# A change to a kernel

A Trainium2 kernel in Tile. Each change is traced through the code before it is run; then its result is given, and at the end why.

## The inputs

From the reference program:

~~~python
D_MODEL = 1024
BATCH = 1
SEQ = 1024
DEPTH = 1
SSD_D_INNER = 1024
SSD_HEAD_DIM = 64
SSD_HEADS = SSD_D_INNER // SSD_HEAD_DIM
SSD_GROUPS = 2
SSD_D_STATE = 128
SSD_CONV = 4
SSD_CHUNK = 128
SSD_CONV_DIM = SSD_D_INNER + 2 * SSD_GROUPS * SSD_D_STATE
SSD_NORM_EPS = 1e-5
DA_HEADS = 8
DA_HEAD_DIM = 64
DA_WIDTH = DA_HEADS * 2 * DA_HEAD_DIM
ROPE_THETA = 500000.0
ROPE_DIM = DA_HEAD_DIM // 4
Q_BLOCK = 128
SUBLN_EPS = 1e-5
D_FF = 2816
FFN_CONV = 3
N_BRANCH = 2
NORM_EPS = 1e-6
IN_SPLITS = (
    SSD_D_INNER,
    SSD_D_INNER + SSD_CONV_DIM,
    SSD_D_INNER + SSD_CONV_DIM + SSD_HEADS,
    SSD_D_INNER + SSD_CONV_DIM + SSD_HEADS + DA_WIDTH,
    SSD_D_INNER + SSD_CONV_DIM + SSD_HEADS + 2 * DA_WIDTH,
    SSD_D_INNER + SSD_CONV_DIM + SSD_HEADS + 3 * DA_WIDTH,
)
IN_WIDTH = SSD_D_INNER + SSD_CONV_DIM + SSD_HEADS + 3 * DA_WIDTH + N_BRANCH * D_MODEL
kernel_name = 'hybrid_ssd_diffattn_gated_convffn'
~~~

The reference program's inputs, by name, type and shape:

~~~text
x: float32 [1, 1024, 1024]
c: float32 [1, 1024]
w_ada: float32 [1, 1024, 6144]
b_ada: float32 [1, 6144]
pre_norm1_w: float32 [1, 1024]
w_in: float32 [1, 1024, 7696]
conv_ssd_w: float32 [1, 4, 1536]
conv_ssd_b: float32 [1, 1536]
dt_bias: float32 [1, 16]
a_log: float32 [1, 16]
d_skip: float32 [1, 16]
ssd_norm_w: float32 [1, 1024]
w_ssd_o: float32 [1, 1024, 1024]
lambda_q1: float32 [1, 64]
lambda_k1: float32 [1, 64]
lambda_q2: float32 [1, 64]
lambda_k2: float32 [1, 64]
subln_w: float32 [1, 128]
w_attn_o: float32 [1, 1024, 1024]
w_out: float32 [1, 1024, 1024]
post_norm1_w: float32 [1, 1024]
pre_norm2_w: float32 [1, 1024]
w_up: float32 [1, 1024, 5632]
conv_ffn_w: float32 [1, 3, 5632]
conv_ffn_b: float32 [1, 5632]
w_down: float32 [1, 2816, 1024]
post_norm2_w: float32 [1, 1024]
~~~

## The kernel

This version passes the check below. Parts that the changes do not touch are left out, as marked.

~~~python
import math
from collections import deque
from contextlib import ExitStack
import numpy as np
import concourse.bass as bass
import concourse.tile as tile
from concourse import mybir
from concourse._compat import with_exitstack
F32 = mybir.dt.float32
F32R = mybir.dt.float32r
AF = mybir.ActivationFunctionType
ALU = mybir.AluOpType
AX = mybir.AxisListType
P = 128
D = 1024
S = 1024
HALF = 512
KD = D // P
# ... lines 19 to 25 stand in the diff
NVEC = 269
R_DTB, R_AL, R_DS, R_LAM = 0, 16, 32, 48
NROW = 48 + 256
class Slots:
    def __init__(self, pool, n):
        self.pool = pool
        self.free_list = list(range(n))
        self.of = {}
    def get(self, name, dtype=F32, shape=(P, D)):
        k = self.free_list.pop(0)
        t = self.pool.tile(list(shape), dtype, tag=f"s{k}", name=name, bufs=1)
        self.of[id(t)] = (k, t)
        return t
    def take(self, old, *args):
        self.put(old)
        return self.get_last(*args)
    def get_last(self, *args):
        self.free_list.insert(0, self.free_list.pop())
        return self.get(*args)
    def put(self, *tiles):
        for t in tiles:
            k, _ = self.of.pop(id(t))
            self.free_list.append(k)
@with_exitstack
def kernel_body(ctx: ExitStack, tc: tile.TileContext, a: dict, out: bass.AP, dbg=None):
    nc = tc.nc
    V, A, G, T, SP = nc.vector, nc.scalar, nc.gpsimd, nc.tensor, nc.sync
    cp = ctx.enter_context(tc.tile_pool(name="cp", bufs=1))
    wp = ctx.enter_context(tc.tile_pool(name="wp", bufs=1))
    sp = ctx.enter_context(tc.tile_pool(name="sp", bufs=1))
    pp = ctx.enter_context(tc.tile_pool(name="pp", bufs=1, space=bass.MemoryType.PSUM))
    dp = ctx.enter_context(tc.tile_pool(name="dp", bufs=1, space=bass.MemoryType.DRAM))
    SL = Slots(sp, NSLOT)
    def const(name, shape, dtype=F32):
        return cp.tile(shape, dtype, tag=name, name=name)
# ... lines 61 to 64 left out
    def ps_wa(name):
        return pp.tile([P, HALF], F32, tag="wa", name=name, bufs=2)
    def ps_wb(name):
        return pp.tile([P, HALF], F32, tag="wb", name=name, bufs=1)
    def ps_wc(name):
        return pp.tile([P, HALF], F32, tag="wc", name=name, bufs=1)
    def split(hi, lo, raw):
        A.activation(hi, raw, AF.Copy)
        V.tensor_tensor(lo, raw, hi.bitcast(F32), op=ALU.subtract)
    def load_block(ap, name):
        raw = wp.tile([P, KD, P], F32, tag="wraw", name=f"{name}_raw", bufs=3)
        SP.dma_start(raw.rearrange("p k c -> p (k c)"), ap)
        hi = wp.tile([P, KD, P], F32R, tag="whi", name=f"{name}_hi", bufs=4)
        lo = wp.tile([P, KD, P], F32R, tag="wlo", name=f"{name}_lo", bufs=4)
        split(hi, lo, raw)
        return hi, lo
    def load_moving(src, k0, nk, c0, w, name):
        raw = wp.tile([P, nk, w], F32, tag="wraw", name=f"{name}_raw", bufs=3)
        SP.dma_start(raw, src[k0 * P : (k0 + nk) * P, c0 : c0 + w].rearrange("(k p) c -> p k c", p=P))
        hi = wp.tile([P, nk, w], F32R, tag="whi", name=f"{name}_hi", bufs=4)
        lo = wp.tile([P, nk, w], F32R, tag="wlo", name=f"{name}_lo", bufs=4)
        split(hi, lo, raw)
        return hi, lo
    def mm3(ps, pairs):
        n = len(pairs)
        for i, ((lh, ll), (rh, rl)) in enumerate(pairs):
            T.matmul(ps, lh, rh, start=(i == 0), stop=False)
            T.matmul(ps, lh, rl, start=False, stop=False)
            T.matmul(ps, ll, rh, start=False, stop=(i == n - 1))
    def block_half(ps, w, x, half):
        mm3(ps, [((w[0][:, k, :], w[1][:, k, :]), (x[k][half][:, 0, :], x[k][half][:, 1, :])) for k in range(KD)])
    def new_hl(name):
        return SL.get(name, F32R, (P, 2, HALF))
# ... lines 98 to 109 stand in the diff
    V.memset(nhalf, -0.5)
    def rstd_of(dst, ss, mean_scale, eps):
        V.tensor_scalar(dst, ss, mean_scale, eps, op0=ALU.mult, op1=ALU.add)
# ... lines 113 to 315 stand in the diff
    yd = [dp.tile([P, D], F32, tag=f"yd{i}", name=f"yd{i}") for i in range(8)]
    gsd = [dp.tile([P, S], F32, tag=f"gsd{j}", name=f"gsd{j}") for j in range(8)]
    gad = [dp.tile([P, S], F32, tag=f"gad{j}", name=f"gad{j}") for j in range(8)]
    msd = [dp.tile([P, S], F32, tag=f"msd{j}", name=f"msd{j}") for j in range(8)]
    atd = [dp.tile([P, S], F32, tag=f"atd{j}", name=f"atd{j}") for j in range(8)]
    x1d = [dp.tile([P, D], F32, tag=f"x1d{i}", name=f"x1d{i}") for i in range(8)]
# ... lines 322 to 329 left out
    rowd = [dp.tile([1, D], F32, tag=f"rowd{i}", name=f"rowd{i}") for i in range(4)]
    xcd = dp.tile([P, 8, KD, P], F32, tag="xcd", name="xcd")
    h12d = [dp.tile([P, S], F32, tag=f"h12d{k}", name=f"h12d{k}") for k in range(KH)]
    def store_qk(kind, b, hi, lo):
        hi, lo = hi.bitcast(F32), lo.bitcast(F32)
# ... lines 335 to 342 left out
                pieces.append((m, 16 + d0, r, n))
                r += n
        for m, d0, r, n in pieces:
            if kind == "w_q":
                SP.dma_start(qd[m][d0 : d0 + n, :], hi[r : r + n, :])
                SP.dma_start(qd[m][64 + d0 : 64 + d0 + n, :], lo[r : r + n, :])
# ... lines 349 to 355 stand in the diff
    thirds = ((0, 346), (346, 346), (692, 348))
    z_raw, wz = [], []
    def fetch_z(c0, wdt, kp):
        raw = zraw[:, :, :wdt] if kp == 3 else wp.tile([P, 2, wdt], F32, tag="wraw", name=f"wz{c0}_{kp}_raw", bufs=3)
        SP.dma_start(raw, a["w_zdt"][2 * kp * P : (2 * kp + 2) * P, c0 : c0 + wdt].rearrange("(k p) c -> p k c", p=P))
        return raw
    def split_z(c0, wdt, kp, raw):
        hi = wp.tile([P, 2, wdt], F32R, tag="whi", name=f"wz{c0}_{kp}_hi", bufs=4)
        lo = wp.tile([P, 2, wdt], F32R, tag="wlo", name=f"wz{c0}_{kp}_lo", bufs=4)
        split(hi, lo, raw)
# ... lines 366 to 368 left out
    def x_load():
        if not x_loads:
            return
        n, m = x_loads.pop(0)
        kind, i, j = pairs[m]
        src = {"gs": ("w_gate", "w_gate"), "xbc": ("w_xbc", "w_xbc"), "qk": ("w_q", "w_k")}[kind]["fv".index(n)]
        t = xw[n, m] = wp.tile([P, 2, KH, P], F32, tag="wraw", name=f"xw{n}{m}", bufs=3)
        SP.dma_start(t.rearrange("p h k c -> p (h k c)"), a[src][(i, j)["fv".index(n)]])
    def x_left(m, p):
# ... lines 378 to 380 left out
        if n == "t4":
            return xw["v", m][:, 1]
        i, j = {"t2": (0, 0), "t1": (0, 1), "t3": (1, 0), "b22": (1, 1)}[n]
        return sab[i][:, j]
    def x_split(m, p):
        i = 7 * m + p
        t = xhl[m, p] = wp.tile([P, 2, KH, P], F32R, tag=("whi", "wlo")[i % 2], name=f"xw{m}_{order[p][0]}", bufs=4)
        A.activation(t[:, 0], x_left(m, p), AF.Copy)
        V.tensor_tensor(t[:, 1], x_left(m, p), t[:, 0].bitcast(F32), op=ALU.subtract)
    def x_sum(m, i):
        if m >= len(pairs):
            return
        (a11, a12), (a21, a22) = [[xw[n, m][:, h] for h in range(2)] for n in "fv"]
        (s2, s1), (s3, s4) = [[t[:, h] for h in range(2)] for t in sab]
        o, x_, y_, op = ((s1, a21, a22, ALU.add), (s2, s1, a11, ALU.subtract), (s3, a11, a21, ALU.subtract), (s4, a12, s2, ALU.subtract))[i]
        V.tensor_tensor(o, x_, y_, op=op)
    def x_ahead(m, p):
        m, p = m + p // 7, p % 7
        if m < len(pairs):
            x_split(m, p)
            if p in (4, 6):
                x_load()
    def x_mms(m, p):
# ... lines 404 to 406 left out
        for k in range(KH):
            wh, wl = t[:, 0, k, :], t[:, 1, k, :]
            xh_, xl_ = HX[n][k][:, 0, :], HX[n][k][:, 1, :]
# ... lines 410 to 414 left out
    def ada_load():
        nonlocal n_ald
        if n_ald < 32:
            r, k = divmod(n_ald, KD)
            ada_of[n_ald] = adas[n_ald % len(adas)]
            SP.dma_start(ada_of[n_ald], a["w_ada"][k * P : (k + 1) * P, r * D : (r + 1) * D])
            n_ald += 1
    def ada_sum(load=True):
        nonlocal n_ada
        r, k = divmod(n_ada, KD)
        acc, src = accr[r % 2], ada_of.pop(n_ada)
        n_ada += 1
        if k == 0:
            V.tensor_scalar(acc, src, scl[:, 0:1], None, op0=ALU.mult)
        else:
            V.scalar_tensor_tensor(acc, src, scl[:, k : k + 1], acc, op0=ALU.mult, op1=ALU.add)
# ... lines 431 to 434 left out
    def post(m, step):
# ... lines 436 to 438 left out
        if kind == "gs":
            if step % 4 == 0:
                A.activation(c_, c_, AF.Tanh, scale=0.5)
                SP.dma_start(gsd[b], c_)
        elif kind == "qk":
            w_ = ("w_q", "w_k")[n]
            if step % 4 == 0:
                hi = u_of[m, n] = SL.get(f"xqh{n}", F32R)
                A.activation(hi, c_, AF.Copy, scale=qscale[w_])
            elif step % 4 == 1:
                hi, lo = u_of[m, n], SL.get(f"xql{n}", F32R)
                V.scalar_tensor_tensor(lo, c_, qscale[w_], hi.bitcast(F32), op0=ALU.mult, op1=ALU.subtract)
                store_qk(w_, b, hi, lo)
                SL.put(hi, lo)
        else:
            cw = vec[:, V_CW + 4 * b : V_CW + 4 * b + 4]
            d = step % 4 + 1
            if d == 1:
                u_of[m, n] = SL.get(f"xbcT{b}")
                A.activation(u_of[m, n], c_, AF.Identity, scale=cw[:, 3:4], bias=vec[:, V_CB + b : V_CB + b + 1])
# ... lines 459 to 461 left out
            else:
                A.activation(u, u, AF.Silu)
                if b < 8:
                    SP.dma_start(xcd[:, :, b, :], u.rearrange("p (c t) -> p c t", t=P))
                    SL.put(u)
                else:
# ... lines 468 to 557 stand in the diff
        pmx = singles.enter_context(tc.tile_pool(name="pmx", bufs=1, space=bass.MemoryType.PSUM))
        def ps_x(i, name):
            return pmx.tile([P, HALF], F32, tag=f"x{i}", name=name, bufs=1)
        for m, (kind, *_) in enumerate(pairs):
            last = m == len(pairs) - 1
            cg, cv = cgv[m % 2]
            x_, z_ = (0, 2) if m % 2 else (1, 3)
            bank = xbank[m] = {"X": ps_x(x_, f"xx{m}"), "Z": ps_x(z_, f"xz{m}")}
# ... lines 566 to 571 left out
            for p in range(7):
                if p == 3:
                    bank["Y"] = ps_wa(f"xy{m}")
                x_mms(m, p)
                if p == 0:
                    if m > 0:
                        x_sum(m, 3)
                    x_ahead(m, 3)
                    if m > 0:
                        A.copy(cgv[(m - 1) % 2][1][:, :HALF], xbank[m - 1]["X"])
                elif p == 1:
                    A.copy(ev_[:, 0, :], bank["X"])
                    if m > 0:
                        x_sum(m, 2)
                    x_ahead(m, 4)
                elif p == 2:
                    V.tensor_tensor(cg[:, :HALF], bank["Z"], ev_[:, 0, :], op=ALU.add)
                    x_ahead(m, 5)
                elif p == 3:
                    A.copy(ev_[:, 1, :], bank["X"])
                    x_ahead(m, 6)
                elif p == 4:
                    A.copy(ev_[:, 0, :], bank["Y"])
                    x_ahead(m, 7)
                elif p == 5:
                    V.tensor_tensor(cv[:, HALF:], bank["X"], ev_[:, 0, :], op=ALU.add)
                    x_sum(m + 1, 0)
                    x_ahead(m, 8)
                else:
                    V.tensor_tensor(cg[:, HALF:], bank["Y"], ev_[:, 1, :], op=ALU.add)
                    x_sum(m + 1, 1)
# ... lines 603 to 609 left out
                if last:
                    SL.put(*HX[order[p][0]]) if order[p][0][0] == "t" else None
                    if p == 4:
                        for k in range(KH):
                            hT[k][1] = new_hl(f"b12_{k}")
                            SP.dma_start(hT[k][1].rearrange("p h t -> p (h t)").bitcast(F32), h12d[k])
# ... lines 616 to 620 left out
                    for _ in range(max(0, p - 4)):
                        wz.append(split_z(*thirds[0], len(wz), z_raw.pop(0)))
        m = len(pairs) - 1
        A.copy(cgv[m % 2][1][:, :HALF], xbank[m]["X"])
# ... lines 625 to 631 left out
    def down_sums(k):
        (b11, b12), (b21, b22) = [(t[:, 0, :], t[:, 1, :]) for t in wdr[k % 2]]
        t1, t2, t3, t4 = wds[0][:, 0, :], wds[0][:, 1, :], wds[1][:, 0, :], wds[1][:, 1, :]
        V.tensor_tensor(t1, b12, b11, op=ALU.subtract)
        yield
        V.tensor_tensor(t2, b22, t1, op=ALU.subtract)
        SP.dma_start(wtd["12"][:, k, :, :], wds[0])
        yield
        V.tensor_tensor(t3, b22, b12, op=ALU.subtract)
        yield
        V.tensor_tensor(t4, b21, t2, op=ALU.subtract)
# ... lines 643 to 659 left out
    aexp = const("aexp", [P, NH])
    CH = 8 * NH
    f = lambda t: t.rearrange("p c h -> p (c h)")
    def decays_a():
        t0 = f(sp0_)
        t1 = sp1_
        x_ = f(dtr)
# ... lines 667 to 670 left out
        V.tensor_scalar(t1, t0, 2.0, None, op0=ALU.add)
# ... lines 672 to 674 left out
        V.tensor_tensor(t0, t0, t1, op=ALU.mult)
        yield
        V.tensor_tensor(t1, t0, t0, op=ALU.mult)
# ... lines 678 to 686 left out
        V.tensor_tensor(dtf, dtf, t0, op=ALU.mult)
        yield
        V.scalar_tensor_tensor(dtf, x_, 0.0, dtf, op0=ALU.max, op1=ALU.add)
# ... lines 690 to 707 left out
    def decays_c():
        at_ = SL.get("acs", F32R)
        V.memset(acT.bitcast(F32), 0.0)
        for half in range(2):
            pt = ps_wa(f"acT_ps{half}")
# ... lines 713 to 717 left out
    def decays_d():
        src = acd.rearrange("(n h) (c l) -> n c h l", n=2, l=P)
# ... lines 720 to 731 left out
    def ada_row(r):
        g, acc = r + 2, accr[r % 2]
        br, nr = brow[0:1, :], nrow[0:1, :]
        for half in range(2):
# ... lines 736 to 745 left out
    with tc.manual_schedule(engines={EN.PE, EN.DVE, EN.Activation, EN.SP}):
# ... lines 747 to 805 left out
    vev = SL.get("vev", F32, (P, 2, HALF))
    SL.put(hi_t)
    GW = HALF
# ... lines 809 to 825 left out
        for _ in range(min(n, len(bg))):
# ... lines 827 to 834 left out
        raw = wp.tile([P, 2, HALF], F32, tag="wraw", name=f"wv{vh}_{kp}_raw", bufs=3)
        SP.dma_start(raw, a["w_v"][2 * kp * P : (2 * kp + 2) * P, vh * HALF : (vh + 1) * HALF].rearrange("(k p) c -> p k c", p=P))
        return raw
    def split_v(vh, kp, raw):
        hi = wp.tile([P, 2, HALF], F32R, tag="whi", name=f"wv{vh}_{kp}_hi", bufs=4)
        lo = wp.tile([P, 2, HALF], F32R, tag="wlo", name=f"wv{vh}_{kp}_lo", bufs=4)
# ... lines 841 to 843 left out
        def low(k):
            return lambda: V.tensor_tensor(lo[:, k], raw[:, k], hi[:, k].bitcast(F32), op=ALU.subtract)
# ... lines 846 to 885 left out
        for _ in range(n):
# ... lines 887 to 892 left out
    def chunk_in(u):
        c, g, tok, hs, gs, y = at_(u)
# ... lines 895 to 897 left out
        px, pc = pm[:, 0, :], pm[:, 1, :]
# ... lines 899 to 911 left out
    def chunk_decay(u):
        c, g, tok, hs, gs, y = at_(u)
# ... lines 914 to 922 left out
    def chunk_mask(u, b4):
        c, g, tok, hs, gs, y = at_(u)
        mv = M[g][:, 4 * b4 : 4 * b4 + 4, :]
        V.tensor_tensor(mv, mv, cbm[:, g : g + 1, :].broadcast_to([P, 4, P]), op=ALU.mult)
    def chunk_out(u, mask):
        c, g, tok, hs, gs, y = at_(u)
# ... lines 929 to 933 left out
        py = ps_wb(f"py{c}_{g}")
# ... lines 935 to 942 left out
    def chunk_state(u):
        c, g, tok, hs, gs, y = at_(u)
# ... lines 945 to 953 left out
    def chunk_norm(c):
        y = yt[c % 2]
        def square():
            for g in range(2):
                gs = slice(g * GW, (g + 1) * GW)
# ... lines 959 to 961 left out
        def scale():
            for g in range(2):
                gs = slice(g * GW, (g + 1) * GW)
# ... lines 965 to 985 left out
            seq_w[n] = wp.tile([P, KD, P], F32, tag="wraw", name=f"{kind}{b}_raw", bufs=3)
# ... lines 987 to 991 left out
    with tc.manual_schedule(engines={EN.PE, EN.DVE, EN.Activation, EN.SP}):
# ... lines 993 to 1004 left out
        V.reduce_sum(lams, lamt, axis=AX.X)
# ... lines 1006 to 1051 left out
        for dst, src in ((khi_, khd), (klo_, kld)):
# ... lines 1053 to 1060 left out
        ps = (ps_wa, ps_wb, ps_wa, ps_wc)[n_turn % 4](f"ytr{k}_{half}")
# ... lines 1062 to 1067 left out
    hi, lo = [SL.get(f"th{n}", F32R) for n in ("hi", "lo")]
# ... lines 1069 to 1074 left out
            seq_w[n] = [wp.tile([P, KD, P], F32R, tag=f"w{x_}", name=f"{seq[n][0]}{seq[n][1]}_{x_}", bufs=4) for x_ in ("hi", "lo")]
# ... lines 1076 to 1079 left out
        G.tensor_tensor(qf, qf, ropc, op=ALU.mult)
        V.tensor_tensor(sw, sw, rops, op=ALU.mult)
        V.tensor_tensor(qf, qf, sw, op=ALU.add)
        split(hi, lo, qf)
    turns = [((0, 1), (2, 3, 4)), ((5, 6, 7), ())] * 2
    with tc.manual_schedule(engines={EN.PE, EN.DVE, EN.Activation, EN.SP}):
# ... lines 1086 to 1145 left out
    blocks = [(kind, b) for b in (3, 4, 5) for kind in ("w_q", "w_k")] + [("ga", 0)]
# ... lines 1147 to 1153 left out
            raws[n] = wp.tile([P, KD, P], F32, tag="wraw", name=f"{kind}{j}_raw", bufs=3)
            SP.dma_start(raws[n].rearrange("p k c -> p (k c)"), a["w_gate"][8 + j] if kind == "ga" else a[kind][j])
    def split_later(n):
# ... lines 1157 to 1160 left out
        hi = wp.tile([P, KD, P], F32R, tag="whi", name=f"{kind}{j}_hi", bufs=4)
        lo = wp.tile([P, KD, P], F32R, tag="wlo", name=f"{kind}{j}_lo", bufs=4)
        splits[n] = hi, lo
        def part(k0):
            return lambda: V.tensor_tensor(lo[:, k0 : k0 + 4], raw[:, k0 : k0 + 4], hi[:, k0 : k0 + 4].bitcast(F32), op=ALU.subtract)
# ... lines 1166 to 1202 left out
    def load_heads(j):
        b = j % 2
        last = 2 + ((j + 1) * 96 - 1) // P
# ... lines 1206 to 1215 left out
        for _ in range(n):
# ... lines 1217 to 1269 left out
        at = aTs[0][:, (k0 // 4 + i) % 2]
# ... lines 1271 to 1275 left out
    def values(t, k0, at, nk):
        j, i = items[t]
        grp, qi = divmod(i, 4)
        if qi == 0 and k0 == 0:
            po_of[j, grp] = ps_wc(f"o{j}_{grp}").rearrange("p (q d) -> p q d", d=P)
        for k in range(nk):
            kt = k0 + k
            T.matmul(po_of[j, grp][:, qi, :], at[:, k, :], vt[j % 2][:, kt, :], start=(kt == 0), stop=(kt == i))
# ... lines 1284 to 1308 left out
        A.activation(oe, ptr, AF.Copy, scale=subw)
# ... lines 1310 to 1332 left out
            raw_ao[j] = wp.tile([P, KD, P], F32, tag="wraw", name=f"wao{j}_raw", bufs=3)
# ... lines 1334 to 1336 left out
            hi, lo = w_ao[j] = [wp.tile([P, KD, P], F32R, tag=f"w{n}", name=f"wao{j}_{n}", bufs=4) for n in ("hi", "lo")]
# ... lines 1338 to 1342 left out
    done = 0
    with tc.manual_schedule(engines={EN.PE, EN.DVE, EN.Activation, EN.Pool}):
        for _ in range(NFIRST - 6):
# ... lines 1346 to 1480 left out
    pm = ctx.enter_context(tc.tile_pool(name="pm", bufs=1, space=bass.MemoryType.PSUM))
# ... lines 1482 to 1493 left out
        for _ in range(n):
# ... lines 1495 to 1498 left out
            t = wt[kind, m] = wp.tile([P, 2, KH, P], F32, tag="wraw", name=f"wu{kind}{m}", bufs=3)
# ... lines 1500 to 1534 left out
    def w_sum(m, i):
# ... lines 1536 to 1539 left out
        o, x_, y_, op = ((s1, a21, a22, ALU.add), (s2, s1, a11, ALU.subtract), (s3, a11, a21, ALU.subtract), (s4, a12, s2, ALU.subtract))[i]
        V.tensor_tensor(o, x_, y_, op=op)
# ... lines 1542 to 1567 left out
        V.tensor_tensor(g_, g_, uv, op=ALU.mult)
# ... lines 1569 to 1574 left out
    def up_gsum(m, i):
# ... lines 1576 to 1578 left out
        o, x_, y_, op = ((s1, l21, l22, ALU.add), (s2, s1, l11, ALU.subtract), (s3, l11, l21, ALU.subtract), (s4, l12, s2, ALU.subtract))[i]
        V.tensor_tensor(o, x_, y_, op=op)
# ... lines 1581 to 1595 left out
        half, q = divmod(i, 4)
# ... lines 1597 to 1622 left out
        V.tensor_scalar(x1, tm, r_, None, op0=ALU.mult)
    part = lambda t, k: t[k // 2][:, k % 2, :]
    col = lambda k: dict(scale=a2c[:, k : k + 1], bias=sh2c[:, k : k + 1])
    def first_half(k):
        ps = ps_wa(f"h2tr{k}_0")
# ... lines 1628 to 1631 left out
        hr = part((hb1, hb2)[k // KH], kk)
# ... lines 1633 to 1639 left out
        ps = [ps_wa(f"h2tr{k}_1") if k % 2 == 0 else ps_wb(f"h2tr{k}_1"), ps_wa(f"h2tr{k + KH}_1") if k % 2 == 0 else ps_wc(f"h2tr{k + KH}_1")]
# ... lines 1641 to 1646 left out
    def low(n, k, src):
        V.tensor_tensor(HB[n][k][:, 1, :], part(src, k), HB[n][k][:, 0, :].bitcast(F32), op=ALU.subtract)
# ... lines 1649 to 1655 left out
        V.tensor_tensor(part(tbs, k), part(c22, k), part(r1s, k), op=ALU.subtract)
        high("t2", k, tbs)
    ev_of = lambda m, i: evs[m % 2][:, i, :]
    with tc.manual_schedule(engines={EN.PE, EN.DVE, EN.Activation, EN.Pool}):
        k0, k1 = range(KH), range(KH, KD)
        units = list(range(KD))
# ... lines 1662 to 1841 left out
        def left_part(p, kp):
# ... lines 1843 to 1852 left out
            src = gld[n] if n[0] == "a" else gld["s12" if n in ("s1", "s2") else "s34"][:, :, 1 - int(n[1]) % 2, :]
# ... lines 1854 to 1861 left out
            raw = wp.tile([P, 2, HALF], F32, tag="wraw", name=f"wd{n}_{kp}_raw", bufs=3)
# ... lines 1863 to 1899 left out
        for n, x_ in enumerate(early):
            convs[2 + (n + 3) // 7, (n + 3) % 7] = x_
        for m in range(2, NPAIR):
# ... lines 1903 to 1906 left out
            for p in range(2 if m == 2 else 0, 7):
# ... lines 1908 to 1940 left out
                for f_, *x_ in todo:
                    f_(*x_)
                if m == NPAIR - 1:
# ... lines 1944 to 1949 left out
                    elif p == 5:
                        wd[0] = right_part(0, 0)
        SL.put(*hls)
        dbank = {"X": [ps_wa("dx0"), ps_wa("dx1"), ps_wb("dx2"), ps_wc("dx3")], "Y": [ps_m(i, f"dy{i}") for i in range(4)]}
        m = NPAIR - 1
        A.copy(cgv[m % 2][1][:, :HALF], banks[m]["X"])
        rest = [[(up_conv, m, i)] for i in range(4)] + [[(up_conv, m, 4), (up_gsum, m, 0)], [(up_gsum, m, i) for i in range(1, 4)]]
        for kp in range(KP):
            for q in range(4):
# ... lines 1959 to 1961 left out
                elif q == 1 and kp + 2 < KP:
                    left_part(0, kp + 2)
                elif q == 2:
                    if kp < KP - 1:
                        left_part(1, kp)
                    for f_, *x_ in rest[kp]:
                        f_(*x_)
# ... lines 1969 to 1974 left out
    ssf = const("ssf", [P, 8, 2])
    rsf = const("rsf", [P, 8])
    SP.dma_start(g2r, rowd[3].broadcast_to([P, D]))
    def finish(i, ch, src, junk):
        csl = slice(ch * HALF, (ch + 1) * HALF)
        o = fo[i][:, csl]
        A.activation(junk, src, AF.Square, accum_out=ssf[:, i, ch : ch + 1])
        V.tensor_tensor(o, src, g2r[:, csl], op=ALU.mult)
    def write_out(i):
        r_ = rsf[:, i : i + 1]
        V.tensor_tensor(r_, ssf[:, i, 0:1], ssf[:, i, 1:2], op=ALU.add)
        rstd_of(r_, r_, 1.0 / D, 1e-6)
# ... lines 1987 to 1989 left out
    for p, (ln, rn, bk) in enumerate(downs):
        bank = dbank[bk]
        last = p == len(downs) - 1
        if p > 0:
            wd = {}
            n_k = KP - 3 if last else KP
# ... lines 1996 to 2001 left out
        for q in range(4):
            if rn == "b11" or rn == "t2":
                A.copy(e_of(0, q), bank[q])
            elif rn == "b21":
# ... lines 2006 to 2008 left out
            elif rn == "t1":
                A.copy(e_of(1, q), bank[q])
            elif rn == "t3":
                V.tensor_tensor(fo[4 + q][:, HALF:], bank[q], e_of(1, q), op=ALU.add)
                finish(4 + q, 1, fo[4 + q][:, HALF:], e_of(1, q))
            elif rn == "b22":
# ... lines 2015 to 2021 left out
def host_arrays(i):
    f = lambda n: np.ascontiguousarray(i[n])[0]
    blocks = lambda w: np.ascontiguousarray(
        w.reshape(8, 128, -1, 128).transpose(2, 1, 0, 3).reshape(w.shape[1] // 128, 128, 1024)
    )
    cols = lambda v: v.reshape(-1, 128).T
    w_in = f("w_in")
    z, xbc, dtc, q, k, v, gates = np.split(w_in, [1024, 2560, 2576, 3600, 4624, 5648], axis=1)
    heads = np.arange(1024).reshape(16, 64)
    rot_first = np.concatenate([heads[:, :16].ravel(), heads[:, 16:].ravel()])
    b_ada = f("b_ada")
    taps = lambda w: w.reshape(w.shape[0], -1, 128).transpose(2, 1, 0).reshape(128, -1)
    vec = np.concatenate(
        [cols(b_ada[:1024]), cols(b_ada[1024:2048]), cols(f("pre_norm1_w")), taps(f("conv_ssd_w")), cols(f("conv_ssd_b")),
         cols(f("ssd_norm_w")), cols(f("subln_w")), taps(f("conv_ffn_w")), cols(f("conv_ffn_b"))], axis=1)
    rows = np.concatenate([f("dt_bias"), f("a_log"), f("d_skip"), f("lambda_q1"), f("lambda_k1"), f("lambda_q2"), f("lambda_k2")])[None]
    norms = np.stack([f("post_norm1_w"), f("pre_norm2_w"), f("pre_norm2_w"), f("post_norm2_w")])
    s = np.arange(128)
    inv = np.power(np.float64(500000.0), -np.arange(0, 16, 2) / 16.0).astype(np.float32)
    ang = (np.arange(1024, dtype=np.float32)[:, None] * inv[None, :]).astype(np.float64)
    cs, sn = np.cos(ang).astype(np.float32).T, np.sin(ang).astype(np.float32).T
    ropc = np.tile(np.concatenate([cs, cs]), (8, 1))
    rops = np.tile(np.concatenate([-sn, sn]), (8, 1))
    return {
# ... lines 2046 to 2054 stand in the diff
        "norms": norms,
        "w_xbc": blocks(xbc),
        "w_zdt": np.ascontiguousarray(np.concatenate([dtc, z], axis=1)),
        "w_q": blocks(q[:, rot_first]),
        "w_k": blocks(k[:, rot_first]),
        "w_v": np.ascontiguousarray(v),
        "w_gate": blocks(gates),
        "w_ssd_o": blocks(f("w_ssd_o")),
        "w_attn_o": blocks(f("w_attn_o")),
        "w_out": f("w_out"),
        "w_up": blocks(f("w_up")),
        "w_down": f("w_down"),
        "ident": np.eye(128, dtype=np.float32),
        "tri": (s[:, None] <= s[None, :]).astype(np.float32),
        "maskneg": np.where(s[None, :] <= s[:, None], np.float32(0), np.float32(NEG)).astype(np.float32),
        "sel": ((s[:, None] // 32 == np.arange(16)[None, :] % 2) & (s[:, None] % 8 == np.arange(16)[None, :] // 2) & (s[:, None] % 32 < 16)).astype(np.float32),
# ... lines 2071 to 2073 left out
def kernel(**inputs):
# ... lines 2075 to 2083 left out
    return r.results[0]["out_0_dram"].reshape(1, 1024, 1024)
~~~

## The check

Each version is built for the chip and then run in the instruction-level simulator with its race detector on. The run must end, and the outputs must be finite and agree with the reference within bounds. A version can fail by a data race, a semaphore race, a deadlock, NaN or inf, wrong values, a read of memory that it has not written, or a refusal by the build. The simulator fills memory that was never written with NaN and refuses most reads of bytes that still belong to an earlier tile. Tile gives a tile its slot at its first write; tiles of one tag take their slots in the order in which the code first writes them, while other ready work may be reordered; a deadlock over slots is found when the kernel is built.

## Change 1, to the kernel above

~~~diff
--- before.py
+++ after.py
@@ -19,7 +19,7 @@
 NH = 16
 NFF = 22
 NSLOT = 43
-WARM = 44
+WARM1, WARM2, WARM3 = 8, 24, 8
 LAM_INIT = 0.8 - 0.6 * math.exp(-0.3 * 0)
 NEG = -1.0e30
 V_B1S, V_B1C, V_PN1, V_CW, V_CB, V_SN, V_SUB, V_FW, V_FB = 0, 8, 16, 24, 72, 84, 92, 93, 225
@@ -98,12 +98,16 @@
     def dump(name, ap):
         if dbg is not None and name in dbg:
             SP.dma_start(dbg[name], ap)
+    xts = [SL.get(f"xt{i}") for i in range(8)]
+    def load_x(i):
+        SP.dma_start(xts[i], a["x"][i * P : (i + 1) * P, :])
+    load_x(0)
     cT = const("cT", [P, KD])
     SP.dma_start(cT, a["cT"])
     ident = const("ident", [P, P])
     SP.dma_start(ident, a["ident"])
+    load_x(1)
     vec = const("vec", [P, NVEC])
-    SP.dma_start(vec, a["vec"])
     ones = const("ones", [P, P])
     V.memset(ones, 1.0)
     nhalf = const("nhalf", [P, 8])
@@ -113,203 +117,110 @@
         G.tensor_tensor(dst, dst, nhalf[:, : dst.shape[-1]], op=ALU.pow)
     scl = const("scl", [P, KD])
     A.activation(scl, cT, AF.Silu)
-    scl2 = const("scl2", [P, KD, 2])
-    V.tensor_copy(scl2, scl[:, :, None].broadcast_to([P, KD, 2]))
     hT = [[new_hl(f"hT{k}_{h}") for h in range(2)] for k in range(KD)]
     ss1 = const("ss1", [P, 8])
     rs1 = const("rs1", [P, 8])
-    xts = [SL.get(f"xt{i}") for i in range(8)]
-    junk = SL.get("junk0")
-    adat = [SL.get(f"adat{i}", F32, (P, 4, 2, P)) for i in range(6)]
-    acc0 = [SL.get(f"acc0_{i}", F32, (P, 2, 2, P)) for i in range(2)]
     diag = SL.get("diag", F32, (P, 8, P))
+    crow = SL.get("crow")
+    adat = [[SL.get(f"ada{s}{n}") for n in "ac"] for s in range(3)]
+    rrow = SL.get("rrow", F32, (P, 2, HALF))
+    raw3 = SL.get("wf3_raw", F32, (P, KD, P))
     KH = KD // 2
     hr = [[[SL.get(f"hr{r}{h}{i}", F32, (P, 2, HALF)) for i in range(2)] for h in range(2)] for r in range(2)]
+    junk_a = hr[1][1][0].rearrange("p k t -> p (k t)")
+    junk_v = hr[1][1][1].rearrange("p k t -> p (k t)")
     sh1 = const("sh1", [P, KD])
     a1 = const("a1", [P, KD])
-    def load_x(i):
-        SP.dma_start(xts[i], a["x"][i * P : (i + 1) * P, :])
-    def square_x(i):
-        A.activation(junk, xts[i], AF.Square, accum_out=ss1[:, i : i + 1])
-    def rstd_x(i):
-        rstd_of(rs1[:, i : i + 2], ss1[:, i : i + 2], 1.0 / D, 1e-6)
+    b1c1 = const("b1c1", [P, KD])
+    def load_mod(j, n):
+        SP.dma_start(adat[j % 3][n], a["w_ada1"][j, n])
+    xT = {}
+    def load_xT(k):
+        xT[k] = SL.take(xts[k - 1], f"xT{k}")
+        SP.dma_start(xT[k], a["xT"][k])
+    def square_act(i):
+        A.activation(junk_a, xts[i], AF.Square, accum_out=ss1[:, i : i + 1])
+    def dot(out, in0, in1, junk):
+        V.tensor_tensor_reduce(out=junk, in0=in0, in1=in1, scale=1.0, scalar=0.0, op0=ALU.mult, op1=ALU.add, accum_out=out)
+    def square_dve(i):
+        dot(ss1[:, i : i + 1], xts[i], xts[i], junk_v)
+    def rstd_x(half):
+        rstd_of(rs1[:, 4 * half : 4 * half + 4], ss1[:, 4 * half : 4 * half + 4], 1.0 / D, 1e-6)
     def diag_x(i):
         V.tensor_scalar(diag[:, i, :], ident, rs1[:, i : i + 1], None, op0=ALU.mult)
-    def wada(j, k):
-        return adat[(2 * j + k // 4) % 6][:, k % 4]
-    def load_mod(j):
-        for b in range(2):
-            SP.dma_start(adat[(2 * j + b) % 6].rearrange("p k g c -> p (k g c)"), a["w_ada1"][2 * j + b])
-    mps = {}
-    n_b = 0
-    def next_bank(name):
-        nonlocal n_b
-        n_b += 1
-        return (ps_wb, ps_wc)[n_b % 2](name)
-    def mod_pe(j):
-        mps[j] = next_bank(f"mod{j}")
-        for g in range(2):
-            for k in range(KD):
-                T.matmul(mps[j][:, 2 * g : 2 * g + 2], wada(j, k)[:, g, :], scl2[:, k, :], start=(k == 0), stop=(k == KD - 1))
-    def mod_sum(j, k):
-        acc = acc0[j % 2][:, k % 2]
-        if k < 2:
-            V.tensor_scalar(acc, wada(j, k), scl[:, k : k + 1], None, op0=ALU.mult)
-        else:
-            V.scalar_tensor_tensor(acc, wada(j, k), scl[:, k : k + 1], acc, op0=ALU.mult, op1=ALU.add)
-        if k == KD - 1:
-            V.tensor_tensor(acc0[j % 2][:, 0], acc0[j % 2][:, 0], acc, op=ALU.add)
-    def mod_cols(j):
-        mps[j] = next_bank(f"mod{j}")
-        for g in range(2):
-            T.matmul(mps[j][:, 2 * g : 2 * g + 2], acc0[j % 2][:, 0, g, :], ones[:, 0:2], start=True, stop=True)
+    def mod_dot(j, n):
+        t = adat[j % 3][n]
+        dot((sh1, a1)[n][:, j : j + 1], t, crow, t)
     def mod_end(j):
-        mp = mps[j]
-        V.tensor_tensor(sh1[:, j : j + 1], mp[:, 0:1], vec[:, V_B1S + j : V_B1S + j + 1], op=ALU.add)
-        V.tensor_tensor(a1[:, j : j + 1], mp[:, 2:3], vec[:, V_B1C + j : V_B1C + j + 1], op=ALU.add)
-        V.scalar_tensor_tensor(a1[:, j : j + 1], a1[:, j : j + 1], 1.0, vec[:, V_PN1 + j : V_PN1 + j + 1], op0=ALU.add, op1=ALU.mult)
-    def turn_x(k, half):
-        ps = next_bank(f"xtr{k}_{half}")
+        V.tensor_tensor(sh1[:, j : j + 1], sh1[:, j : j + 1], vec[:, V_B1S + j : V_B1S + j + 1], op=ALU.add)
+        V.scalar_tensor_tensor(a1[:, j : j + 1], a1[:, j : j + 1], b1c1[:, j : j + 1], vec[:, V_PN1 + j : V_PN1 + j + 1], op0=ALU.add, op1=ALU.mult)
+    def factors(half):
+        ps = ps_wc(f"rr{half}")
+        T.matmul(ps, ones, diag[:, 4 * half : 4 * half + 4, :], start=True, stop=True)
+        A.copy(rrow[:, half, :], ps)
+    def turn_x0(half):
+        ps = ps_wc(f"xtr{half}")
         for q in range(4):
-            i = 4 * half + q
-            T.matmul(ps[:, q * P : (q + 1) * P], xts[i][:, k * P : (k + 1) * P], diag[:, i, :], start=True, stop=True)
+            T.matmul(ps[:, q * P : (q + 1) * P], xts[4 * half + q][:, :P], diag[:, 4 * half + q, :], start=True, stop=True)
         return ps
-    def make_h(k, half, ps):
-        xh = hr[k // KH][half][k % KH // 2][:, k % 2, :]
-        hi, lo = hT[k][half][:, 0, :], hT[k][half][:, 1, :]
-        A.activation(xh, ps, AF.Identity, scale=a1[:, k : k + 1], bias=sh1[:, k : k + 1])
+    xh_of = lambda k, half: hr[k // KH][half][k % KH // 2][:, k % 2, :]
+    def scale_x(k, half, eng=None):
+        (eng or G).tensor_tensor(xh_of(k, half), xT[k][:, half * HALF : (half + 1) * HALF], rrow[:, half, :], op=ALU.mult)
+    def make_h(k, half, src=None):
+        xh, hi = xh_of(k, half), hT[k][half][:, 0, :]
+        A.activation(xh, xh if src is None else src, AF.Identity, scale=a1[:, k : k + 1], bias=sh1[:, k : k + 1])
         A.activation(hi, xh, AF.Copy)
-        return lambda: V.tensor_tensor(lo, xh, hi.bitcast(F32), op=ALU.subtract)
-    firsts = (("w_xbc", 0), ("w_xbc", 1), ("w_gate", 0))
-    raw0 = [wp.tile([P, KD, P], F32, tag="wraw", name=f"wf{b}_raw", bufs=3) for b in range(3)]
-    w0 = [[wp.tile([P, KD, P], F32R, tag=f"w{n}", name=f"wf{b}_{n}", bufs=4) for n in ("hi", "lo")] for b in range(3)]
+    def low_h(k, half):
+        V.tensor_tensor(hT[k][half][:, 1, :], xh_of(k, half), hT[k][half][:, 0, :].bitcast(F32), op=ALU.subtract)
+    NF = 4
+    firsts = (("w_xbc", 0), ("w_xbc", 1), ("w_gate", 0), ("w_gate", 1))
+    raw0 = [wp.tile([P, KD, P], F32, tag="wraw", name=f"wf{b}_raw", bufs=3) for b in range(3)] + [raw3]
+    w0 = [[wp.tile([P, KD, P], F32R, tag=f"w{n}", name=f"wf{b}_{n}", bufs=4) for n in ("hi", "lo")] for b in range(NF)]
     px0 = [ps_mm("xbc0"), ps_mm("xbc1")]
     pg0 = [ps_wa("gs0_0"), ps_wa("gs0_1")]
+    pg1 = [None, None]
+    bank_of = lambda b, half: px0[b][:, half, :] if b < 2 else (pg0, pg1)[b - 2][half]
     def load_first(k0, k1):
         for b, (n, i) in enumerate(firsts):
             SP.dma_start(raw0[b][:, k0:k1, :].rearrange("p k c -> p (k c)"), a[n][i][:, k0 * P : k1 * P])
-    def first_high(b, k0, k1, on_act=True):
-        if on_act:
-            A.activation(w0[b][0][:, k0:k1], raw0[b][:, k0:k1], AF.Copy)
-        else:
-            V.tensor_copy(w0[b][0][:, k0:k1], raw0[b][:, k0:k1])
+    def first_high(b, k0, k1):
+        A.activation(w0[b][0][:, k0:k1], raw0[b][:, k0:k1], AF.Copy)
     def first_low(b, k0, k1):
         V.tensor_tensor(w0[b][1][:, k0:k1], raw0[b][:, k0:k1], w0[b][0][:, k0:k1].bitcast(F32), op=ALU.subtract)
-    def products(k, half):
-        for b in range(3):
-            o = px0[b][:, half, :] if b < 2 else pg0[half]
+    def products(k, half, blocks=range(NF)):
+        for b in blocks:
+            o = bank_of(b, half)
             wh, wl = w0[b][0][:, k, :], w0[b][1][:, k, :]
             xh_, xl_ = hT[k][half][:, 0, :], hT[k][half][:, 1, :]
             T.matmul(o, wh, xh_, start=(k == 0), stop=False)
             T.matmul(o, wl, xh_, start=False, stop=False)
             T.matmul(o, wh, xl_, start=False, stop=(k == KD - 1))
-    EN = mybir.EngineType
-    with tc.manual_schedule(engines={EN.PE, EN.DVE, EN.Activation, EN.SP}):
-        for i in range(4):
-            load_x(i)
-        load_mod(0)
-        load_first(0, 2)
-        load_mod(1)
-        load_x(4)
-        load_x(5)
-        load_mod(2)
-        load_first(2, 4)
-        load_x(6)
-        load_x(7)
-        for _ in range(WARM):
+    def warm(n):
+        for _ in range(n):
             T.matmul(pg0[1][:, :P], ones, ones, start=True, stop=True)
-        for i in (0, 2):
-            square_x(i)
-            square_x(i + 1)
-            rstd_x(i)
-        mod_pe(0)
-        load_mod(3)
-        load_first(4, 8)
-        for i in range(4):
-            diag_x(i)
-        first_high(0, 0, 2, False)
-        pt0 = turn_x(0, 0)
-        mod_end(0)
-        first_high(1, 0, 2)
-        first_low(0, 0, 2)
-        low = make_h(0, 0, pt0)
-        first_high(2, 0, 2)
-        first_low(1, 0, 2)
-        first_low(2, 0, 2)
-        low()
-        pt0 = turn_x(1, 0)
-        square_x(4)
-        mod_pe(1)
-        load_mod(4)
-        square_x(5)
-        mod_end(1)
-        products(0, 0)
-        low = make_h(1, 0, pt0)
-        rstd_x(4)
-        pt0 = turn_x(2, 0)
-        for k in range(KD):
-            mod_sum(2, k)
-            if k == 1:
-                low()
-        for b in range(3):
-            first_high(b, 2, 4)
-        products(1, 0)
-        mod_cols(2)
-        load_mod(5)
-        square_x(6)
-        for b in range(3):
-            first_low(b, 2, 4)
-        mod_end(2)
-        low = make_h(2, 0, pt0)
-        square_x(7)
-        rstd_x(6)
-        low()
-        sums = [(j, k) for j in range(3, KD) for k in range(KD)]
-        for i in range(4, 8):
-            diag_x(i)
-        units = [(k, 1) for k in range(3)] + [(k, h) for k in range(3, KD) for h in range(2)]
-        last, done_before = (2, 0), None
-        for n, u in enumerate(units):
-            pt0 = turn_x(*u)
-            low = make_h(*u, pt0)
-            done, ready = None, done_before
-            for m in range(4):
-                if m == 2 and ready is not None:
-                    mod_end(ready)
-                if not sums:
-                    continue
-                j, k = sums.pop(0)
-                mod_sum(j, k)
-                if k == KD - 1:
-                    done = j
-                    if j + 3 < KD:
-                        load_mod(j + 3)
-            low()
-            if n == 0:
-                for b in range(3):
-                    first_high(b, 4, 8)
-            elif n < 4:
-                first_low(n - 1, 4, 8)
-            products(*last)
-            last = u
-            if done is not None:
-                mod_cols(done)
-            done_before = done
-        products(*last)
-        SL.put(junk, diag, *adat, *acc0, *xts)
+    gw = {}
+    def gate_load(j):
+        gw[j] = wp.tile([P, KD, P], F32, tag="wraw", name=f"wgs{j}_raw", bufs=3)
+        SP.dma_start(gw[j].rearrange("p k c -> p (k c)"), a["w_gate"][j])
+    def gate_split(j, own=False):
+        if own:
+            hi, lo = [SL.get(f"wgs{j}_{n}", F32R, (P, KD, P)) for n in ("hi", "lo")]
+        else:
+            hi, lo = [wp.tile([P, KD, P], F32R, tag=f"w{n}", name=f"wgs{j}_{n}", bufs=4) for n in ("hi", "lo")]
+        split(hi, lo, gw[j])
+        gw[j] = hi, lo
+    (r11, r12), (r21, r22) = hr
+    def sub(o, x_, y_, k, eng=None):
+        (eng or V).tensor_tensor(part(o, k), part(x_, k), part(y_, k), op=ALU.subtract)
     order = (("b11", "X"), ("b21", "Z"), ("t2", "X"), ("t1", "Y"), ("t3", "X"), ("b22", "Y"), ("t4", "X"))
     pairs = [("gs", 4, 5), ("gs", 6, 7), ("qk", 2, 2)] + [("xbc", b, b + 1) for b in range(2, 12, 2)]
     HX = {"b11": [hT[k][0] for k in range(KH)], "b21": [hT[k + KH][0] for k in range(KH)], "b22": [hT[k + KH][1] for k in range(KH)]}
     b12 = [hT[k][1] for k in range(KH)]
     qscale = {"w_q": 0.125, "w_k": 1.0}
     rows = const("rows", [P, NROW])
-    SP.dma_start(rows, a["rows"].broadcast_to([P, NROW]))
     tri = const("tri", [P, P])
-    SP.dma_start(tri, a["tri"])
     maskneg = const("maskneg", [P, P])
-    SP.dma_start(maskneg, a["maskneg"])
     selr = const("selr", [P, NH])
-    SP.dma_start(selr, a["sel"])
     sel = const("sel_r", [P, NH], F32R)
     zd = [dp.tile([P, D], F32, tag=f"zd{i}", name=f"zd{i}") for i in range(8)]
     vd = [dp.tile([P, D], F32, tag=f"vd{i}", name=f"vd{i}") for i in range(8)]
@@ -349,7 +260,7 @@
             else:
                 SP.dma_start(khd[m][d0 : d0 + n, :], hi[r : r + n, :])
                 SP.dma_start(kld[m][d0 : d0 + n, :], lo[r : r + n, :])
-    def gate_out(ps, half, dst):
+    def gate_out(ps, half, dst, vev):
         e = vev[:, half, :]
         A.activation(e, ps, AF.Tanh, scale=0.5)
         SP.dma_start(dst[:, half * HALF : (half + 1) * HALF], e)
@@ -468,90 +379,197 @@
                     xbcT[b] = u
     steps_at = {"gs": {0: (0,), 1: (4,)}, "qk": {0: (0, 1), 2: (4, 5)}, "xbc": {0: (0,), 1: (1,), 2: (2,), 3: (4,), 4: (3, 5), 5: (6,), 6: (7,)}}
     part = lambda t, k: t[k // 2][:, k % 2, :]
+    def gate_half(j, half):
+        ps = ps_wa(f"gs{j}_{half}")
+        block_half(ps, gw[j], hT, half)
+        return ps
+    def hi_of(n, k, src):
+        A.activation(HX[n][k][:, 0, :], part(src, k), AF.Copy)
+    def lo_of(n, k, src):
+        V.tensor_tensor(HX[n][k][:, 1, :], part(src, k), HX[n][k][:, 0, :].bitcast(F32), op=ALU.subtract)
+    EN = mybir.EngineType
     with tc.manual_schedule(engines={EN.PE, EN.DVE, EN.Activation, EN.SP}):
-        V.tensor_copy(sel, selr)
-        vev = SL.get("vev", F32, (P, 2, HALF))
+        load_x(2)
+        load_x(3)
+        load_mod(0, 0)
+        load_mod(0, 1)
+        SP.dma_start(vec, a["vec"])
+        load_first(0, 2)
+        for i in range(4, 8):
+            load_x(i)
+        load_mod(1, 0)
+        load_mod(1, 1)
+        warm(WARM1)
+        dg = diag
+        V.tensor_tensor(dg, ident[:, None, :].broadcast_to([P, KD, P]), scl[:, :, None].broadcast_to([P, KD, P]), op=ALU.mult)
+        pc = [ps_wc("crow0"), ps_wb("crow1")]
+        for n in range(2):
+            T.matmul(pc[n], ones, dg[:, 4 * n : 4 * n + 4, :], start=True, stop=True)
+        square_act(0)
+        A.copy(crow[:, :HALF], pc[0])
+        V.tensor_copy(crow[:, HALF:], pc[1])
+        pg1[0] = ps_wb("gs1_0")
+        warm(WARM2)
+        square_dve(1)
+        square_act(2)
+        square_dve(3)
+        rstd_x(0)
+        mod_dot(0, 0)
+        for i in range(4):
+            diag_x(i)
+        pt = turn_x0(0)
+        warm(WARM3)
+        mod_dot(0, 1)
+        V.tensor_scalar(b1c1, vec[:, V_B1C : V_B1C + KD], 1.0, None, op0=ALU.add)
+        mod_end(0)
+        load_xT(1)
+        load_mod(2, 0)
+        load_mod(2, 1)
+        load_xT(2)
+        load_first(2, 4)
+        load_mod(3, 0)
+        load_mod(3, 1)
+        load_xT(3)
+        first_high(0, 0, 2)
+        make_h(0, 0, pt)
+        factors(0)
+        for b in range(1, NF):
+            first_high(b, 0, 2)
+        for b in range(2):
+            first_low(b, 0, 2)
+        low_h(0, 0)
+        for b in range(2, NF):
+            first_low(b, 0, 2)
+        products(0, 0)
+        square_act(4)
+        square_dve(5)
+        square_act(6)
+        square_dve(7)
+        rstd_x(1)
+        mod_dot(1, 0)
+        for i in range(4, 8):
+            diag_x(i)
+        pt = turn_x0(1)
+        make_h(0, 1, pt)
+        factors(1)
+        mod_dot(1, 1)
+        mod_end(1)
+        low_h(0, 1)
+        pg1[1] = ps_wc("gs1_1")
+        products(0, 1)
+        load_first(4, 8)
+        load_mod(4, 0)
+        load_mod(4, 1)
+        load_xT(4)
+        units = [(k, h) for k in range(1, KD) for h in range(2)]
+        scale_x(1, 0, V)
+        scale_x(1, 1)
+        scale_x(2, 0)
+        for n, (k, half) in enumerate(units):
+            if n + 3 < len(units):
+                scale_x(*units[n + 3])
+            make_h(k, half)
+            low_h(k, half)
+            if n == 1:
+                for b in range(NF):
+                    first_high(b, 2, 4)
+                    first_low(b, 2, 4)
+            if n in (2, 3, 4, 5):
+                first_high(n - 2, 4, 8)
+                first_low(n - 2, 4, 8)
+            if k + 1 < KD:
+                mod_dot(k + 1, half)
+                if half:
+                    mod_end(k + 1)
+            if n == 9:
+                SL.put(xts[7], xT.pop(1))
+                gate_split(2, True)
+            if n == 12:
+                SL.put(*[xT.pop(j) for j in (2, 3, 4, 5)])
+                HX["t2"] = [new_hl(f"xt2_{j}") for j in range(KH)]
+                for j in (0, 1):
+                    sub(r22, r22, r12, j)
+                    hi_of("t2", j, r22)
+            if n == 13:
+                SL.put(xT.pop(6), crow)
+                vev = SL.get("vev", F32, (P, 2, HALF))
+                gate_out(pg0[0], 0, gsd[0], vev)
+                sub(r22, r22, r12, 2)
+                hi_of("t2", 2, r22)
+                lo_of("t2", 0, r22)
+                lo_of("t2", 1, r22)
+            products(k, half)
+            if half and k + 4 < KD:
+                j = k + 4
+                load_mod(j, 0)
+                load_mod(j, 1)
+                load_xT(j)
+            if n in (6, 7):
+                gate_load(n - 4)
+            if n == 8:
+                for j in range(KH):
+                    SP.dma_start(h12d[j], b12[j].rearrange("p h t -> p (h t)").bitcast(F32))
+            if 9 <= n < 13:
+                sub(r12, r12, r11, n - 9, G)
+            if n == 11:
+                x_load()
+        SP.dma_start(rows, a["rows"].broadcast_to([P, NROW]))
+        SP.dma_start(tri, a["tri"])
+        SP.dma_start(maskneg, a["maskneg"])
+        SP.dma_start(selr, a["sel"])
+        x_load()
+        SL.put(diag, *[t for p_ in adat for t in p_], rrow, raw3, *xT.values())
+        vev1 = SL.get("vev1", F32, (P, 2, HALF))
         cgv = [None, [SL.get(f"xc{n}1") for n in "gv"]]
-        for n in ("t2", "t1", "t3", "t4"):
-            HX[n] = [new_hl(f"x{n}_{k}") for k in range(KH)]
-        gw = {}
-        def gate_load(j):
-            gw[j] = wp.tile([P, KD, P], F32, tag="wraw", name=f"wgs{j}_raw", bufs=3)
-            SP.dma_start(gw[j].rearrange("p k c -> p (k c)"), a["w_gate"][j])
-        def gate_split(j):
-            hi, lo = [wp.tile([P, KD, P], F32R, tag=f"w{n}", name=f"wgs{j}_{n}", bufs=4) for n in ("hi", "lo")]
-            split(hi, lo, gw[j])
-            gw[j] = hi, lo
-        def gate_half(j, half):
-            ps = ps_wa(f"gs{j}_{half}")
-            block_half(ps, gw[j], hT, half)
-            return ps
-        def hi_of(n, k, src):
-            A.activation(HX[n][k][:, 0, :], part(src, k), AF.Copy)
-        def lo_of(n, k, src):
-            V.tensor_tensor(HX[n][k][:, 1, :], part(src, k), HX[n][k][:, 0, :].bitcast(F32), op=ALU.subtract)
-        def sub(o, x_, y_, k):
-            V.tensor_tensor(part(o, k), part(x_, k), part(y_, k), op=ALU.subtract)
-        (r11, r12), (r21, r22) = hr
-        for j in range(1, 4):
-            gate_load(j)
-        for k in range(KH):
-            SP.dma_start(h12d[k], b12[k].rearrange("p h t -> p (h t)").bitcast(F32))
-        gate_split(1)
-        for half in range(2):
-            gate_out(pg0[half], half, gsd[0])
+        sub(r22, r22, r12, 3)
+        pg = gate_half(2, 0)
+        gate_out(pg0[1], 1, gsd[0], vev)
         for n in range(2):
             for half in range(2):
                 A.copy(cgv[1][n][:, half * HALF : (half + 1) * HALF], px0[n][:, half, :])
-        x_load()
-        pg = gate_half(1, 0)
         for k in range(KH):
-            sub(r12, r12, r11, k)
-            sub(r22, r22, r12, k)
-            hi_of("t2", k, r22)
-            if k > 0:
-                lo_of("t2", k - 1, r22)
-        gate_out(pg, 0, gsd[1])
-        gate_split(2)
+            sub(r11, r22, r11, k, G)
+        hi_of("t2", 3, r22)
+        lo_of("t2", 2, r22)
         lo_of("t2", 3, r22)
-        pg = gate_half(1, 1)
+        for half in range(2):
+            gate_out(pg1[half], half, gsd[1], vev1)
+        for n in ("t1", "t3"):
+            HX[n] = [new_hl(f"x{n}_{k}") for k in range(KH)]
+        pg_ = gate_half(2, 1)
+        gate_out(pg, 0, gsd[2], vev)
+        gate_split(3)
         x_load()
         for k in range(KH):
+            sub(r21, r21, r22, k, G)
             hi_of("t1", k, r12)
-            sub(r11, r22, r11, k)
             lo_of("t1", k, r12)
-        gate_out(pg, 1, gsd[1])
         SL.put(*r12)
         sab = [SL.get(f"xsab{i}", F32, (P, 2, KH, P)) for i in range(2)]
-        for half in range(2):
-            pg = gate_half(2, half)
-            if half == 0:
-                for k in range(KH):
-                    sub(r21, r21, r22, k)
-                    hi_of("t3", k, r11)
-                gate_split(3)
-            else:
-                for k in range(KH):
-                    lo_of("t3", k, r11)
-                    hi_of("t4", k, r21)
-            gate_out(pg, half, gsd[2])
-        x_load()
+        SL.put(*gw[2], vev1)
+        HX["t4"] = [new_hl(f"xt4_{k}") for k in range(KH)]
+        pg = gate_half(3, 0)
+        gate_out(pg_, 1, gsd[2], vev)
+        for k in range(KH):
+            hi_of("t3", k, r11)
+            lo_of("t3", k, r11)
+        x_split(0, 0)
+        x_split(0, 1)
+        pg_ = gate_half(3, 1)
+        gate_out(pg, 0, gsd[3], vev)
+        for i in range(4):
+            x_sum(0, i)
+        for k in range(KH):
+            hi_of("t4", k, r21)
+        x_split(0, 2)
+        for k in range(KH):
+            lo_of("t4", k, r21)
+        gate_out(pg_, 1, gsd[3], vev)
         SL.put(*r22, *r11)
         evs_x = [SL.get(f"xevs{i}", F32, (P, 2, HALF)) for i in range(2)]
         cgv[0] = [SL.get(f"xc{n}0") for n in "gv"]
-        for half in range(2):
-            pg = gate_half(3, half)
-            if half == 0:
-                for k in range(KH):
-                    lo_of("t4", k, r21)
-                x_split(0, 0)
-                x_split(0, 1)
-            else:
-                for i in range(4):
-                    x_sum(0, i)
-                x_split(0, 2)
-            gate_out(pg, half, gsd[3])
         SL.put(vev, *r21, *b12)
+        V.tensor_copy(sel, selr)
         accr = [SL.get(f"accr{i}") for i in range(2)]
         pairs_of_banks.close()
         singles = ExitStack()
@@ -2046,9 +2064,8 @@
         "x": np.ascontiguousarray(i["x"])[0],
         "cT": np.ascontiguousarray(np.ascontiguousarray(i["c"])[0].reshape(8, 128).T),
         "w_ada": np.ascontiguousarray(f("w_ada")[:, 2048:]),
-        "w_ada1": np.ascontiguousarray(
-            f("w_ada")[:, :2048].reshape(2, 4, 128, 2, 8, 128).transpose(4, 0, 2, 1, 3, 5)
-        ).reshape(16, 128, 1024),
+        "w_ada1": np.ascontiguousarray(f("w_ada")[:, :2048].reshape(1024, 2, 8, 128).transpose(2, 1, 3, 0)),
+        "xT": np.ascontiguousarray(np.ascontiguousarray(i["x"])[0].T).reshape(8, 128, 1024),
         "b_ada": b_ada[None],
         "vec": np.ascontiguousarray(vec),
         "rows": rows,
~~~

### Trace

1. Hunks in order.
   - WARM becomes three counts.
   - x and xts loads move up, and the vec load moves later.
   - scl2, junk, acc0 and the modulation matmuls go. crow, rrow, raw3 and b1c1 arrive, and the six adat tiles become three pairs. Modulation becomes DVE dot products.
   - Feature tiles 1 to 7 come from a host-transposed xT, scaled by rrow on G, except (1, 0), which is scaled on V.
   - A fourth first block gets PSUM banks from tags wb and wc.
   - rows, tri, maskneg and selr loads move later.
   - gate_out takes vev.
   - The two scheduled blocks merge, with new Slots traffic.
   - Host: w_ada1 gets a new layout, and xT is added.

2. Does the slot list run dry? NSLOT is 43. xts take 0-7, hT 8-23, diag 24, crow 25, adat 26-31, rrow 32, raw3 33, hr 34-41. Free: [42]. `take(xts[k-1])` puts slot k-1 at the end, `get_last` brings it to the front, and xT[k] lands in slot k-1.
   - n=9: put 7 and 0, free [42,7,0]; `gate_split(2, True)` takes 42 and 7.
   - n=12: put 1,2,3,4; t2 takes 0,1,2,3, leaving [4].
   - n=13: put 5 and 25; vev takes 4, leaving [5,25].
   - After the loop: put 24, 26-31, 32, 33, 6, making 12. vev1, two cgv and eight for t1/t3 leave [6].
   - r12 gives 36,37; sab takes 6,36. gw[2] and vev1 give 42,7,5; t4 takes 37,42,7,5, exactly four.
   - r22 and r11 give four; evs_x and cgv[0] take four.
   - The final put gives seven and accr takes two. The list never underflows.

3. Is a slot's old tile read after its new owner is created? xT[1..3] replace xts[0..2] after `pt = turn_x0(0)`, the last reader of those. xT[4] replaces xts[3], also after. xT[5], xT[6], xT[7] come at n=1, 3, 5, after turn_x0(1). xT[5] is read by scale_x(5,·), issued at n=5 and 6, and popped at 12. xT[6] is scaled at n=7 and 8, popped at 13. crow's last reader is mod_dot(7,1) at n=11, released at 13. raw3 is last read by first_low(3,4,8) at n=5. The two gw[2] slots are put after `pg_ = gate_half(2, 1)`. No late read is found.

4. Does each scale have its xT? Scaling runs three units ahead. n=3 scales (4,0), and load_xT(4) precedes the loop. n=5 scales (5,0), loaded at the end of n=1. n=7 scales (6,0), loaded at the end of n=3. n=9 scales (7,0), loaded at the end of n=5. Writer precedes reader in each case.

5. adat is three pairs, reused without new tiles. Does any load overwrite unread data in code order? load_mod(3) hits pair 0 after mod_dot(0,1). load_mod(4) hits pair 1 after mod_dot(1,1). load_mod(5), at the end of n=1, hits pair 2 after mod_dot(2,1) of the same trip. j=6 comes at n=3 after mod_dot(3,1), and j=7 at n=5 after mod_dot(4,1). All are WAR edges on tiles, which Tile orders.

6. Modulation values. dg[p,k,c] = ident[p,c]·scl[p,k]; ones.T times it gives scl[c,k] on every row, so crow[k·128+c] = silu(c[k·128+c]). Host `reshape(1024, 2, 8, 128).transpose(2, 1, 3, 0)` gives [j,n] as [column, input row], shift at n=0, scale at n=1. The dot along the free axis matches. a1 = (dot + b_c + 1)·pn1 as before, with b1c1 written before mod_end(0) and vec loaded before both.

7. Normalisation. turn_x0 handles k=0. factors gives rs per token on every row, and xT[k] holds feature 128k+p by token. Their product equals the old diagonal matmul. junk_a and junk_v alias hr[1][1], first scaled for (4,1) at n=4, after all squares. diag serves dg first, and diag_x then waits for the crow matmuls.

8. PSUM. wc in code order: crow0, xtr0, rr0, xtr1, rr1, gs1_1. Each is copied or activated out before the next is written. wb: crow1, then gs1_0, whose first product follows the V copy. Tag wa: gate_out(pg0[0]) at n=13 follows products(7,0) at n=12, so gate_half(2,0) gets that bank. gate_half(2,1) follows gate_out(pg0[1]), and both halves of block 3 also follow a drain. Is a chain wiped by a `start` elsewhere in its bank? The warm matmuls hit pg0[1] before products(0,1), whose `start=(k == 0)` clears again. Two live tiles never share a bank.

9. Weight tags. whi and wlo have four buffers, filled by w0. The next whi/wlo user is gate_split(3), placed after products(7,1); block 2 avoids the tags through `own`. wraw: raw0's three are done at n=4. gate_load(2) and (3) come at n=6 and 7, and x_load at n=11 takes the third. The second x_load needs gw[2]'s raw, split at n=9, and the third follows gate_split(3). No circular wait. First-block chunks 2-3 are split at n=1 before k=2 products at n=2; chunks 4-7 are split by n=5 before k=4 at n=6.

10. Combination sums. r12[j] -= r11[j] on G at n=9..12; r22[0], r22[1] use it at n=12, r22[2] at 13, r22[3] after. r22[2] comes from unit n=11 and r22[3] from n=13. r11 = r22 - r11 and r21 -= r22 follow. This matches the old algebra. h12d stores at n=8 come after (3,1) at n=5. x_split 0 and 1, then four x_sum, then split 2 keep their order.

11. G operands are all SBUF, which is legal for GpSimd. Pool is outside the manual order, yet its reads and writes are tile edges. The SBUF inputs of DVE's new instructions start at partition 0. Moving width is 512 fp32, one bank; the Trainium skill's PSUM page permits it. The matmul has a 3-D moving operand against a 2-D output, and tensor_tensor_reduce has no earlier use in the printed lines. The element counts agree, and nothing printed refuses either. Whether left-out lines use WARM or scl2, and how kernel() declares xT, is not visible.

12. Weighing: no ordered-read, slot, bank or value fault emerged. The riskiest new access is the reuse of slots 42, 7 and 5 for t4, closed by `SL.put(*gw[2], vev1)` standing after gate_half(2,1) and the vev1 stores. What remains is builder acceptance of the dot and of the matmul shapes. The forecast is a pass.

Verdict before the run: it passes the check (chance of passing: 79 in 100).

### Result

The version passed the check.

## Why change 1 passed

A near version deadlocked:

~~~text
DeadlockException: Deadlock detected!
Tile rr1_423 (needed by I-424, InstMatmult from kernel.py::159) is waiting for a slot of tag 'wc' of pool 'pp' (bufs=1); all of that tag's slots are held by xtr1_418.
Tile ws2_0_9010 (needed by I-9012, InstDMACopy from kernel.py::1437) is waiting for a slot of tag 's8' of pool 'sp' (bufs=1); all of that tag's slots are held by hT0_0_93.
If the tiles on a line above must be live at the same time, raise bufs= for their tag or give some of them another tag.
  line 2098, in kernel: with tile.TileContext(nc) as tc:
~~~

From that version to this one:

~~~diff
--- before.py
+++ after.py
@@ -179,5 +179,5 @@
     px0 = [ps_mm("xbc0"), ps_mm("xbc1")]
     pg0 = [ps_wa("gs0_0"), ps_wa("gs0_1")]
-    pg1 = [ps_wb("gs1_0"), None]
+    pg1 = [None, None]
     bank_of = lambda b, half: px0[b][:, half, :] if b < 2 else (pg0, pg1)[b - 2][half]
     def load_first(k0, k1):
@@ -451,6 +451,6 @@
             diag_x(i)
         pt = turn_x0(1)
+        make_h(0, 1, pt)
         factors(1)
-        make_h(0, 1, pt)
         mod_dot(1, 1)
         mod_end(1)
@@ -518,5 +518,4 @@
         SP.dma_start(maskneg, a["maskneg"])
         SP.dma_start(selr, a["sel"])
-        V.tensor_copy(sel, selr)
         x_load()
         SL.put(diag, *[t for p_ in adat for t in p_], rrow, raw3, *xT.values())
@@ -571,4 +570,5 @@
         cgv[0] = [SL.get(f"xc{n}0") for n in "gv"]
         SL.put(vev, *r21, *b12)
+        V.tensor_copy(sel, selr)
         accr = [SL.get(f"accr{i}") for i in range(2)]
         pairs_of_banks.close()
~~~

The tightest place is PSUM tag `wc`, which has `bufs=1`. It carries `crow0`, `xtr0`, `rr0`, `xtr1`, `rr1` and `gs1_1` in turn. Each tile must be drained before the next can take the slot, and the drain must not stand behind an instruction that needs the next tile.

For the second half, `pt = turn_x0(1)` fills `xtr1`. `make_h(0, 1, pt)` then reads it with a ScalarE activation. Only after that does `factors(1)` write `rr1` on TensorE and read it with `A.copy(rrow[:, half, :], ps)`. ScalarE and TensorE are both in `tc.manual_schedule`, so code order holds on each.

The near version called `factors(1)` first. The `rr1` matmul waited for the slot held by `xtr1`. The activation that frees `xtr1` stood on ScalarE behind the copy of `rr1`, and that copy waited for the matmul. The message names exactly this pair: `rr1_423` is waiting and the slot is held by `xtr1_418`. Its second line, `ws2_0_9010` against `hT0_0_93`, is likely a consequence: `products(0, 0)` stands before the `rr1` matmul, but the later matmuls that read `hT0_0`, such as those of `gate_half`, stand behind it on TensorE.

The rule comes from the message together with the code's manual order. The first half already had the safe order: `make_h(0, 0, pt)` before `factors(0)`.

The trace in hindsight. The forecast was right. Step 8 decides it: it lists the `wc` tiles in the correct order and says each is "copied or activated out before the next is written". It does not name the ScalarE order of `make_h` and `factors` that makes this true, and step 12 puts the main risk on the reuse of slots 42, 7 and 5 instead. Recounted, the slot list, the loop trips, the `adat` pairs and the weight tags all hold. 

The result settles the doubts of steps 11 and 12: the builder accepts `tensor_tensor_reduce` and the 3-D moving operand, and the left-out lines do not break on the removed names. Chip behaviour was not run.

To carry over. When two PSUM tiles of a one-buffer tag follow each other under a manual schedule, check on the draining engine that the last reader of the first tile stands before any instruction that waits for the second.
